# A change to a kernel

A Trainium2 kernel in Tile. Each change is traced through the code before it is run; then its result is given, and at the end why.

## The inputs

From the reference program:

~~~python
D_MODEL = 2048
BATCH = 1
SEQ = 512
DEPTH = 1
CHUNK = 64
PLE_DIM = 256
EPS = 1e-6
A_HEADS = 8
A_HEAD_DIM = 128
A_WIDTH = A_HEADS * A_HEAD_DIM
IDX_HEADS = 16
IDX_DIM = 64
TOPK_MAX = 256
R_HEADS = 8
R_KEY_DIM = 128
R_VAL_DIM = 128
R_WIDTH = R_HEADS * R_VAL_DIM
ROPE_BASE = 10000.0
N_BUCKETS = 32
MAX_DISTANCE = 128
SPLITS = (A_WIDTH, A_WIDTH, A_WIDTH, A_WIDTH,
          IDX_HEADS * IDX_DIM, IDX_DIM, IDX_HEADS,
          R_HEADS * R_KEY_DIM, R_HEADS * R_KEY_DIM,
          R_WIDTH, R_WIDTH,
          D_MODEL, D_MODEL)
IN_WIDTH = int(sum(SPLITS))
SPLIT_POINTS = tuple(int(s) for s in np.cumsum(SPLITS)[:-1])
kernel_name = 'hybrid_dsa_retention_gated_block'
_drawn_inputs = setup_inputs
def setup_inputs(seed: int = 0) -> dict:
    key = jax.random.key(seed)
    ks = jax.random.split(key, 14)
    f32 = jnp.float32
    x = jax.random.normal(ks[0], (BATCH, SEQ, D_MODEL), f32)
    p = jax.random.normal(ks[1], (DEPTH, BATCH, SEQ, PLE_DIM), f32)
    offsets = jax.random.randint(ks[2], (BATCH, 1), 0, 64) * CHUNK
    positions = (offsets + jnp.arange(SEQ)[None, :]).astype(jnp.int32)
    w_in = jax.random.normal(ks[3], (DEPTH, D_MODEL, IN_WIDTH), f32) * D_MODEL ** -0.5
    norm_gain = 1.0 + 0.02 * jax.random.normal(ks[4], (DEPTH, D_MODEL), f32)
    w_a_out = jax.random.normal(ks[5], (DEPTH, A_WIDTH, D_MODEL), f32) * A_WIDTH ** -0.5
    w_b_out = jax.random.normal(ks[6], (DEPTH, R_WIDTH, D_MODEL), f32) * R_WIDTH ** -0.5
    w_o = jax.random.normal(ks[7], (DEPTH, D_MODEL, D_MODEL), f32) * D_MODEL ** -0.5
    ret_gn_gain = 1.0 + 0.02 * jax.random.normal(ks[8], (DEPTH, R_WIDTH), f32)
    w_ple = jax.random.normal(ks[9], (DEPTH, PLE_DIM, D_MODEL), f32) * PLE_DIM ** -0.5
    w_ple_gate = jax.random.normal(ks[10], (DEPTH, D_MODEL, D_MODEL), f32) * D_MODEL ** -0.5
    rel_bias = 0.5 * jax.random.normal(ks[11], (N_BUCKETS, A_HEADS), f32)
    final_gain = 1.0 + 0.02 * jax.random.normal(ks[12], (D_MODEL,), f32)
    return {'x': x, 'p': p, 'positions': positions, 'w_in': w_in, 'norm_gain': norm_gain,
            'w_a_out': w_a_out, 'w_b_out': w_b_out, 'w_o': w_o, 'ret_gn_gain': ret_gn_gain,
            'w_ple': w_ple, 'w_ple_gate': w_ple_gate, 'rel_bias': rel_bias,
            'final_gain': final_gain}
def setup_inputs(seed=0):
    import zlib
    import numpy as np
    out = dict(_drawn_inputs(seed))
    spreads = {}
    factors = {'norm_gain': 4.383, 'ret_gn_gain': 8.0, 'rel_bias': 3.247, 'final_gain': 2.908}
    for name, (base, spread) in spreads.items():
        noise = np.random.default_rng([zlib.crc32(name.encode()), seed]).standard_normal(out[name].shape)
        drawn = base * np.exp(spread * noise) if base else spread * noise
        out[name] = __import__('jax').numpy.asarray(drawn.astype(out[name].dtype))
    for name, factor in factors.items():
        out[name] = (out[name] * factor).astype(out[name].dtype)
    return out
~~~

## The kernel

This version passes the check below. Parts that the changes do not touch are left out, as marked.

~~~python
import collections
import contextlib
import heapq
import math
import concourse.bass as bass
import concourse.tile as tile
from concourse import mybir
from concourse.expressions import RuntimeValue
F32 = mybir.dt.float32
F32R = mybir.dt.float32r
BF = mybir.dt.bfloat16
F16 = mybir.dt.float16
# ... lines 13 to 15 left out
OP = mybir.AluOpType
L = 512
D = 2048
KT = D // 128
NH = 8
NT = L // 128
EPS = 1e-6
NEG = -1e30
TOFF = [0, 128, 384, 768]
# ... lines 25 to 33 left out
    fast = False
# ... lines 35 to 39 left out
class Fast:
    fast = True
    dt = F16
    w = 2.0 ** 13
    x = 2.0 ** 4
    a = m = r = 2.0 ** 3
    p = 2.0 ** 7
# ... lines 47 to 53 stand in the diff
SCALE_Q, SCALE_K, SCALE_V, SCALE_P = 128.0 ** -0.5 * 2.0 ** 7, 2.0 ** 3, 2.0 ** 3, 2.0 ** 14
# ... lines 55 to 61 stand in the diff
    fast = cfg.fast
    un_x, un_a, un_m, un_r, un_p = (1.0 / (cfg.w * v) for v in (cfg.x, cfg.a, cfg.m, cfg.r, cfg.p))
    with contextlib.ExitStack() as ctx:
        cp = ctx.enter_context(tc.tile_pool(name="consts", bufs=1))
        up = ctx.enter_context(tc.tile_pool(name="slots", bufs=cfg.u_bufs))
        vp = ctx.enter_context(tc.tile_pool(name="halves", bufs=cfg.v_bufs)) if fast else None
        bp = ctx.enter_context(tc.tile_pool(name="big", bufs=cfg.big_bufs))
        wp = ctx.enter_context(tc.tile_pool(name="weights", bufs=cfg.w_bufs))
        sm = ctx.enter_context(tc.tile_pool(name="small", bufs=8))
        pp = ctx.enter_context(tc.tile_pool(name="psum", bufs=8, space=bass.MemoryType.PSUM))
        dp = ctx.enter_context(tc.tile_pool(name="dram", bufs=1, space=bass.MemoryType.DRAM))
        if MANUAL:
            ctx.enter_context(tc.manual_schedule())
        def U(name, dt=F32):
            return up.tile([128, L], dt, name=name, tag="u")
        def V2(name):
            return vp.tile([128, 2 * L], F16, name=name, tag="v")
# ... lines 79 to 83 left out
        def B(name, dt=F32):
            return bp.tile([128, 1280], dt, name=name, tag="b")
# ... lines 86 to 90 left out
        def S(name, n):
            return sm.tile([128, n], F32, name=name, tag=f"s{n}")
# ... lines 93 to 106 left out
        def low_part(l, src, h, gain=None, checked=False):
# ... lines 108 to 118 left out
                dve.scalar_tensor_tensor(o, x, scale, y, op0=OP.mult, op1=OP.mult)
        raws = []
        units = []
        loaded = {}
# ... lines 123 to 129 stand in the diff
        def block(src, chunks, cols=128):
            ids, k0 = [], 0
            for nk in chunks:
                ids.append(len(units))
                units.append((raw(src, k0, nk, cols), None, nk, cols))
                k0 += nk
            return ids
        def block_pair(s1, s2):
            b11, b12, b21, b22 = (s1, 0), (s2, 0), (s1, 8), (s2, 8)
            first = len(units)
            t = raw(*b12, 8, 128, b22)
            w11, w21, w22 = (raw(*b, 8, 128) for b in (b11, b21, b22))
# ... lines 142 to 161 stand in the diff
            w11, w21, w22 = ([raw(s, k + o, 2, 512) for k in ks] for s, o in ((s1, 0), (s1, 8), (s2, 8)))
            s = [raw(s1, k, 2, 512, (s2, k)) for k in ks]
            in_big.update(t)
            first = len(units)
            for r, plus in ((t, (s1, 0)), (w11, None), (w21, None), (t, (s1, 8)), (w22, None), (t, None), (s, None)):
                units.extend((r[n], plus and (plus[0], plus[1] + k), 2, 512) for n, k in enumerate(ks))
# ... lines 168 to 170 left out
        def add_block(r, b):
            src, k0 = b
            _, _, nk, cols, _ = raws[r]
            pool.dma_start(out=view(raw_tiles[r], nk, cols), in_=src[:, k0:k0 + nk, :], accum_op=OP.add)
        def load_to(n):
            need = max((u[0] for u in units[:n]), default=-1) + 1
# ... lines 177 to 183 stand in the diff
                else:
                    t = wp.tile([128, 8, 128], F32, name="wraw", tag="wraw", bufs=cfg.raw_bufs)
                sp.dma_start(view(t, nk, cols), src[:, k0:k0 + nk, :])
                raw_tiles[i] = t
                if plus is not None:
                    later(12 if i in in_big else 0, lambda i=i, plus=plus: add_block(i, plus))
                state["raw"] += 1
        def split_to(n, lag=None):
            lag = lag or state["lag"]
            while state["split"] < min(n, len(units)):
                i = state["split"]
                load_to(i + 1)
                r, plus, nk, cols = units[i]
                if r in unfinished:
                    unfinished[r]()
                raw = view(raw_tiles[r], nk, cols)
# ... lines 200 to 225 left out
        todo = collections.deque()
        bg = collections.deque()
        waiting = collections.deque()
        soon = []
        tick = [0, 0]
        def later(n, f):
            if n <= 0:
                return f()
            tick[1] += 1
            heapq.heappush(soon, (tick[0] + n, tick[1], f))
        def step():
# ... lines 237 to 242 left out
            elif bg and not waiting and (tick[0] % state["rate"] == 0 or state["owed"]):
# ... lines 244 to 251 left out
        def gemms(jobs, ahead=None, order=None, each=None, apart=0):
            pss = [P(j[4]) for j in jobs]
            seqs = [ksteps(j[0]) for j in jobs]
            late = order is not None
# ... lines 256 to 284 left out
        ALL = slice(0, L)
        def gemm(ids, parts, name, c=ALL, order=None, each=None):
            return gemms([(ids, slice(0, 128), parts, c, name)], order=order, each=each)[0]
        LO, HI = slice(0, 256), slice(256, 512)
        PRODUCTS = ("s3", "a11", "a12", "s4", "s2", "a22", "s1")
        VALUE_PRODUCTS = ("s3", "a11", "a12", "s2", "s4", "a22", "s1")
        RUNS = [(n, part) for part, ns in enumerate(((0, 1), (0, 1), (2, 3), (2, 3, 4), (4, 5), (5, 6), (6,)))
                for n in ns]
# ... lines 293 to 308 stand in the diff
            def minus_both(t, x, y):
                dve.scalar_tensor_tensor(t, x, -1.0, y, op0=OP.mult, op1=OP.subtract)
            add, sub = dve.tensor_add, dve.tensor_sub
            f_q, f_pv, f_r = (add, minus_both, sub) if turned else (sub, sub, add)
            def last():
# ... lines 314 to 334 stand in the diff
            }
            banks = (v, p, q, r, p, v, p)
            runs = [(n, part, range(nk)) for n, part in RUNS]
            early = 4
            if late:
                runs[0:early] = [(n, part, ks) for ks in (range(7), (7,)) for n, part, _ in runs[0:early]]
            ended = [0] * 7
            count = 0
# ... lines 343 to 353 stand in the diff
                w, c = loaded[i][part], (ALL, LO)[part]
# ... lines 355 to 365 stand in the diff
                        pe.matmul(o[:, co], w[:, k], src, start=(n < 4 and begin and k == 0 and j == 0),
                                  stop=(ended[n] == 2 * nk), skip_group_check=True)
                    count += 1
                    if count % (16 // nk) == 0:
                        step()
                if ended[n] == 2 * nk and n in after:
                    after[n]()
        def combos(lo, hi, name, keep=None, by=1.0, checked=False):
            X = {n: [None] * 8 for n in PRODUCTS}
            T = {}
            def parts(n, k, src, sign=1.0):
# ... lines 377 to 448 left out
            def sums(k):
# ... lines 450 to 455 left out
            def one(k, i):
# ... lines 457 to 459 left out
                elif i == 1:
                    sums(k)
                    parts("s3", k, T[k][1][:, LO])
                elif i == 2:
                    parts("s1", k, T[k][0][:, LO])
                    parts("s2", k, T[k][0][:, HI])
                else:
                    parts("s4", k, T.pop(k)[1][:, HI])
# ... lines 468 to 474 stand in the diff
            def views(ns, k):
                return V_[ns, k].rearrange("p (j i c) -> p i j c", j=2, i=2)
            def high(ns, k, src, sign):
                if not fast:
                    for j, n in enumerate(ns):
# ... lines 480 to 486 stand in the diff
            def low(ns, k, src, sign):
                by = None if sign * gain == 1.0 else sign * gain
                if not fast:
                    for j, n in enumerate(ns):
                        low_part(X[n][k][:, HI], src[:, (LO, HI)[j]], X[n][k][:, LO], by, True)
# ... lines 492 to 508 left out
            return X, one
        K8 = (8, 8)
        col = lambda g, m: w_in[g + m]
        AQ, AK, AZ, IQ, RQ, RK, RZ, GA, GB = 0, 8, 16, 24, 32, 40, 48, 56, 72
        u_ik = block(w_ik, (1,) * 4 + (2,) * 6, 512)
# ... lines 514 to 552 stand in the diff
        u_ep = [block_pair(w_gate[m], w_gate[m + 1]) for m in range(cfg.me, MF, 2)]
        u_t = block(w_gt[0], (2,) * 3 + (1,) * 10, 512), block(w_pt[0], (1, 1), 512)
        in_raws.update(u_t[0][3:3 + IN_RAWS])
        g_sb = cp.tile([128, 40], F32, name="g_sb")
        act.dma_start(g_sb, gains)
        ng, fg, gn = g_sb[:, 0:16], g_sb[:, 16:32], g_sb[:, 32:40]
# ... lines 559 to 580 left out
        cs = cp.tile([128, 130], F32, name="cs")
# ... lines 582 to 587 left out
        def rms_acc(src, k, c=ALL):
# ... lines 589 to 598 left out
        ps_w = P("ps_warm")
# ... lines 600 to 607 left out
        def rstd_nat(name, ts=range(NT)):
# ... lines 609 to 616 left out
        def bcast(r, name, ts=range(NT)):
# ... lines 618 to 668 left out
        act.activation(kraw, ps_ikw, AF.Copy, scale=un_x)
        ix = [iq_split(ps) for ps in ps_iqs[0:2]] + [[]]
        later(12, lambda i=ix[2]: i.extend(iq_split(ps_iqs[2])))
# ... lines 672 to 947 left out
        banks = [(t, tuple(range(8 * t + g, 8 * t + g + n))) for t, n in reversed(tuple(enumerate((4, 2, 1, 1))))
                 for g in range(0, 8, n)]
        for n in range(0, len(banks), 4):
# ... lines 951 to 953 left out
            bg.append(lambda run=run: waiting.append(run))
        n_behind[0] += len(bg)
        def split(src, name, lag=0, gain=None, checked=True, to_slot=False):
            h, l = pair(U(name)) if to_slot and fast else both(name + "h", name + "l")
            if isinstance(gain, float) and gain == 1.0:
                gain = None
            later(lag, lambda: act.activation(h, src, AF.Copy, scale=1.0 if gain is None else gain))
            later(lag and lag + 1, lambda: low_part(l, src, h, gain, checked))
            return h, l
# ... lines 963 to 971 left out
        def values(ids, n, each=lambda s: None):
# ... lines 973 to 992 left out
        yd, bd, zd, qd, kd = (dp.tile([NH, 128, L], F32, name=n) for n in ("yd", "bd", "zd", "qd", "kd"))
# ... lines 994 to 1017 left out
            def part(n, src, c, scale, checked=True):
                def high():
                    t = V2("r" + n)
                    E[n] = t[:, 0:c], t[:, c:2 * c]
                    act.activation(E[n][0], src()[:, 0:c], AF.Copy, scale=scale)
                def low():
                    low_part(E[n][1], src()[:, 0:c], E[n][0], scale, checked)
                return high, low
# ... lines 1026 to 1167 left out
        for i in range(2):
            def each(s, i=i):
                if i:
                    x_load(s)
                    if fast and s == KT - 2:
                        split_to(u_av[0][0] + AHEAD)
# ... lines 1174 to 1203 left out
        def values_pair(ids):
            banks = {}
            E = {}
            def copy(n, b):
                E[n] = [U(n) for _ in range(2)]
                for j in range(2):
                    act.activation(E[n][j], banks[b][j], AF.Copy)
            def out(f, b, n, i, half, at=(0, 0), *rest):
                for j in range(2):
                    later(at[j], lambda j=j: value_out(i, 2 * half + j, f, banks[b][j], E[n][j], *(rest or ((2, 3, 10),))))
# ... lines 1214 to 1252 left out
        sgb, sga, mbs = (dp.tile([16, 128, L], F32, name=n) for n in ("sgb", "sga", "mbs"))
# ... lines 1254 to 1259 left out
        def gate_pair(ids, finish, compact=False):
            if state["banks"] and not fast:
                for n in ROUNDS_AT:
                    later(n, late_round)
            t = B("go")
            outs = [t[:, 0:512], t[:, 512:1024]]
            have = [0, 0]
            def done(c0, c1, i, q, f=dve.tensor_add):
                o = outs[i]
                f(o[:, q], c0, c1)
                have[i] += 1
                if have[i] == 2:
                    later(1, lambda: finish(i, o))
            gemm_pair(ids, Xh, done, compact=compact and fast)
        def to(dst, func):
            def finish(i, o):
# ... lines 1276 to 1281 stand in the diff
            state["rate"] = 1 << 30
        for h in range(NH):
            if fast and h == MASKS_FROM:
                state["rate"] = MASK_RATE
            if state["rate"] == BG_RATES[2]:
                later(38, lambda: hold(True))
                later(64, lambda: hold(False))
            if fast:
# ... lines 1290 to 1318 stand in the diff
                    hl, s = both("qk", "qkl"), (SCALE_Q, SCALE_K)[i] * un_x
                    qk_parts[h, i] = hl
                    act.activation(hl[0], o, AF.Copy, scale=s)
                    later(QK_LOW[i], lambda: low_part(hl[1], o, hl[0], s, True))
# ... lines 1323 to 1326 left out
            gate_pair(u_qk[h], qk_out, True)
        def az_pair(n):
            gate_pair(u_az[n], to(zd[2 * n:2 * n + 2], AF.Silu), True)
        if not fast:
            for n in range(NH // 2):
                rz_pair(n, 16 if n else 0)
# ... lines 1333 to 1338 stand in the diff
            hc = slice(128 * (h % 4), 128 * (h % 4) + 128)
            E = {}
            mx = S("mx", 4)
            sums = S("sums", 4)
# ... lines 1343 to 1362 left out
            def parts(n):
                E[n + "s"] = split_wide(E[n], n)
            def logits(t):
# ... lines 1366 to 1371 left out
                elif t:
                    three(ps[:, :ln], E["aqs"], E["aks"], tok(t), slice(0, ln))
                else:
                    pe.matmul(ps[:, :ln], E["aq"][:, tok(t)], E["ak"][:, 0:ln], start=True, stop=True)
# ... lines 1376 to 1388 stand in the diff
                    dve.reciprocal(E["ri"], sums)
                for t in ts:
                    lg = E["bm"][:, TOFF[t]:TOFF[t] + 128 * (t + 1)]
                    act.activation(lg, lg, AF.Copy, scale=E["ri"][:, t:t + 1])
            def turn(i):
# ... lines 1394 to 1442 left out
            def gate(i):
                if i == 0:
                    E["z"] = U("z")
                    sp.dma_start(E["z"], zd[h])
                elif i == 1:
                    if fast:
                        mul_scaled(E["z"], E["po"], E["z"], 1.0 / (SCALE_V * SCALE_P))
                    else:
                        dve.tensor_mul(E["z"], E["z"], E["oT"])
# ... lines 1452 to 1465 stand in the diff
                steps += [(n + 4, lambda i=i: low(i)) for i, n in enumerate(P_TURN)]
                steps += [(n, lambda i=i: outs(i)) for i, n in enumerate(P_OUTS)]
                return steps + [(P_OUTS[-1] + 3, lambda: gate(1))], lambda: gate(2)
            steps = [(-18, loads)] + [(-5, lambda: parts("aq")), (-4, lambda: parts("ak"))] + [(1, mask)]
            steps += [(2 * i, lambda i=i: values_load(i)) for i in range(7)]
            steps += [(n, lambda t=t: logits(t)) for t, n in enumerate((6, 7, 8, 9))]
            steps += [(10, exps), (13, normalize), (15, lambda: gate(0))]
            at = TURN
            steps += [(at, lambda i=i: turn(i)) for i in range(3)]
            steps += [(at + n, lambda i=i: high(i)) for i, n in enumerate((1, 1, 1))]
            steps += [(at + n, lambda i=i: low(i)) for i, n in enumerate((2, 2, 2))]
# ... lines 1477 to 1503 stand in the diff
            if n == NH // 2 - 1:
                while bg or waiting:
                    bg.popleft()() if bg else bias_banks(waiting.popleft())
                todo.extend([late_round] * len(late_rounds))
                for h in range(NH):
                    later(4 + 3 * h, lambda h=h: b_load(h))
                heads = [attention_head(h) for h in range(NH)]
# ... lines 1511 to 1576 stand in the diff
        def r_split(m):
            rparts[m] = split(rt[m], "r", 1, gain=cfg.r)
        for m in range(8):
            if m < 5 and not fast:
                x2 = B("x2")
# ... lines 1582 to 1587 left out
            have = []
            def done(c0, c1, i, q, xc=xc, m=m, have=have):
                have.append(i)
                if fast and len(have) == 4 and m < 7:
                    for n in range(2):
                        later(R_AT[n], lambda n=n: r_split(m + 8 * n))
                for v in (c0, c1):
                    if fast:
                        dve.scalar_tensor_tensor(xc[i][:, q], v, un_m, xc[i][:, q], op0=OP.mult, op1=OP.add)
                    else:
                        dve.tensor_add(xc[i][:, q], xc[i][:, q], v)
# ... lines 1599 to 1607 left out
        todo.extend([lambda k=k: r_split(k) for k in (R_ORDER[14:] if fast else R_ORDER)])
# ... lines 1609 to 1649 left out
        def finish_pair(n, s):
            y = ypair[n]
            def mul():
                dve.tensor_mul(s[:, BOTH], y[:, BOTH], s[:, BOTH])
            def own():
                for i in range(2):
                    residual(2 * n + i)
            def add():
                if fast:
                    for i in range(2):
                        dve.tensor_add(half(y, i), rt[2 * n + i], half(s, i))
                else:
                    dve.tensor_add(y[:, BOTH], y[:, BOTH], s[:, BOTH])
# ... lines 1663 to 1666 left out
            def sums():
# ... lines 1668 to 1678 left out
        for m in range(cfg.me):
# ... lines 1680 to 1682 left out
            pg = gemm(u_e[m], rparts, "ps_pg", order=R_ORDER if m == 0 else None,
                      each=split_second if fast and m == 0 else None)
# ... lines 1685 to 1688 left out
        def gate_e(n, ids):
            s = B("go")
            have = [0, 0]
            def done(c0, c1, i, q):
                dve.tensor_add(half(s, i)[:, q], c0, c1)
                have[i] += 1
                if have[i] == 2:
                    later(1, lambda: act.activation(half(s, i), half(s, i), AF.Sigmoid, scale=un_r))
                    if i:
                        later(1, lambda: finish_pair(n, s))
# ... lines 1699 to 1704 left out
        def y_load(m):
            if m < 6:
                ys[m] = U("y")
                sp.dma_start(ys[m], half(ysd[m // 2], m % 2))
            elif m % 2 == 0:
                t = ypair[m // 2] = B("y2")
                sp.dma_start(t[:, BOTH], ysd[m // 2])
                ys[m], ys[m + 1] = half(t, 0), half(t, 1)
# ... lines 1713 to 1737 left out
        todo.extend([lambda j=j: residual(MF + j) for j in range(4)])
        todo.extend([None] * 4 + [b_rms, None, None, turn_r])
        def wide(ids, parts, pss, ms, natural, steps=None, ahead=AHEAD):
# ... lines 1741 to 1787 left out
            e = cp.tile([128, STATS], I32, name="exps")
# ... lines 1789 to 1806 left out
        sg = [U("sg") for _ in range(4)]
# ... lines 1808 to 1823 left out
        for j in range(4):
# ... lines 1825 to 1830 left out
            pw = P("ps_pw")
# ... lines 1832 to 1848 left out
        todo.extend([lambda m=m: (a_out(m), a_out(m + 1)) for m in range(0, 16, 2)])
# ... lines 1850 to 1917 left out
LAST_LOWS = 44, 100, 15, 22
QUERIES = 18
TURN = 22
# ... lines 1921 to 1930 stand in the diff
              ("vd", 0): 40, ("vd", 1): 45}
KEYS_AT = 30, 31
COMPACT = True, False, True
# ... lines 1934 to 1947 stand in the diff
       17, 18, 19, 20, 21, 22, 23, 24, 25, 26, 27, 28, 29, 30, 31]
def _layout(x, p, positions, w_in, norm_gain, w_a_out, w_b_out, w_o, ret_gn_gain,
            w_ple, w_ple_gate, rel_bias, final_gain):
    import numpy as np
    f32 = np.float32
    def tiles(w, c=128):
        k, n = w.shape
        return np.ascontiguousarray(w.reshape(k // 128, 128, n // c, c).transpose(2, 1, 0, 3))
# ... lines 1956 to 1964 left out
    o["w_in"] = np.concatenate([tiles(w[:, a:b]) for a, b in
                                ((0, 2048), (3072, 5120), (5200, 7248), (8272, 13392))])
    o["w_v"] = tiles(w[:, 2048:3072], 512)
    rv = w[:, 7248:8272].reshape(D, 2, 512)
    for i in range(2):
        o[f"w_r{i}"] = tiles(rv[:, i, :RV[i]], RV[i])[0]
    o["w_ik"] = np.ascontiguousarray(
# ... lines 1972 to 1978 stand in the diff
    o["w_gate"] = tiles(np.asarray(w_ple_gate)[0])
    o["w_gt"] = tiles(np.asarray(w_ple_gate)[0][:, 1536:], 512)
    o["w_pt"] = tiles(np.asarray(w_ple)[0][:, 1536:], 512)
    o["fgb"] = np.ascontiguousarray(np.broadcast_to(np.asarray(final_gain)[None, 1536:], (128, 512)))
    tab = np.asarray(rel_bias)
    t = np.zeros((128, 66), f32)
# ... lines 1985 to 2015 left out
    return np.concatenate([np.concatenate([rows(y), rows(ya)], axis=1), yb])[None]
def kernel(**inputs):
# ... lines 2018 to 2022 left out
    args = [nc.dram_tensor(n, a.shape, mybir.dt.from_np(a.dtype), kind="ExternalInput").ap()
            for n, a in arrays.items()]
    for n, shape in OUTS.items():
        args.append(nc.dram_tensor(n, shape, F32, kind="ExternalOutput").ap())
    with tile.TileContext(nc) as tc:
        with tc.tile_pool(name="flag", bufs=1) as fp:
            flag = fp.tile([1, 1], I32, name="flag")
# ... lines 2030 to 2033 left out
    return _assemble(*(np.asarray(r.results[0][n]) for n in OUTS))
~~~

## The check

Each version is built for the chip and then run in the instruction-level simulator with its race detector on. The run must end, and the outputs must be finite and agree with the reference within bounds. A version can fail by a data race, a semaphore race, a deadlock, NaN or inf, wrong values, a read of memory that it has not written, or a refusal by the build. The simulator fills memory that was never written with NaN and refuses most reads of bytes that still belong to an earlier tile. Tile gives a tile its slot at its first write; tiles of one tag take their slots in the order in which the code first writes them, while other ready work may be reordered; a deadlock over slots is found when the kernel is built. The race detector takes semaphore waits and drains, with what follows from them, as order. Queue order serves between TensorE's matmuls and transposes, except in the row-tile case below; on another engine it does not order a compute instruction's write after an earlier compute instruction's read, whatever the distance. It also counts as data races, when nothing orders them, two engines on one PSUM bank and 32-partition quadrant, reads included; two matmuls from different row tiles of one tiling mode into one bank and quadrant; and two Pool instructions in which different Q7 cores both read or both write the same 16 partitions, the cores being counted from each operand's start partition. A wait on an engine's compute instruction covers its earlier compute instructions. Most reads of SBUF or PSUM bytes last written under another tensor's name are refused, padding included.

## Change 1, to the kernel above

~~~diff
--- before.py
+++ after.py
@@ -47,7 +47,7 @@
     u_bufs, v_bufs, big_bufs, w_bufs, raw_bufs = 28, 44, 5, 3, 7
     x_away = 0
     me = 2
-STATS = 704
+STATS = 736
 INDEX_Q = 2.0 ** -12
 INDEX_K = 2.0 ** 6
 LOGITS = 2.0 ** 10
@@ -55,7 +55,7 @@
 EXP_LOW, EXP_HIGH = 124, 134
 RET_QK, RET_V, RET_AT, RET_S = 2.0 ** 3, 2.0 ** 3, 2.0 ** -4, 2.0 ** -9
 RET_Y = 2.0 ** 5
-def block_kernel(tc, flag, cfg, xT, pT, posb, posq, w_in, w_v, w_r0, w_r1, w_ik, w_a, w_b, w_o, w_ple, w_gate,
+def block_kernel(tc, flag, cfg, xT, pT, posb, posq, w_in, w_v, w_r0, w_r1, w_ik, w_a, w_b, w_ad, w_bd, w_o, w_ple, w_gate,
                  w_gt, w_pt, fgb, tab, gains, cst, dec, out, out_a, out_b):
     nc = tc.nc
     pe, dve, act, pool, sp = nc.tensor, nc.vector, nc.scalar, nc.gpsimd, nc.sync
@@ -123,7 +123,7 @@
         raw_tiles = {}
         unfinished = {}
         state = {"raw": 0, "split": 0, "rate": BG_RATE, "hold": False, "owed": False, "banks": False, "turn": False, "lag": 1}
-        in_raws, in_big, added, narrow_raws = set(), set(), set(), set()
+        in_raws, in_big, added = set(), set(), set()
         def raw(src, k0, nk, cols, plus=None):
             raws.append((src, k0, nk, cols, plus))
             return len(raws) - 1
@@ -142,20 +142,6 @@
             for r, plus in ((t, b11), (w11, b12), (w21, None), (w22, None), (t, w21), (t, None), (w11, None)):
                 units.append((r, plus, 8, 128))
             return list(range(first, first + 7))
-        def narrow_pair(s1, s2):
-            blocks = {"t": (s2, 0), "w11": (s1, 0), "w21": (s1, 4), "w22": (s2, 4)}
-            made = {}
-            def ready(n):
-                if n not in made:
-                    made[n] = raw(*blocks[n], 4, 128, blocks["w22"] if n == "t" else None)
-                    narrow_raws.add(made[n])
-            def unit(n, plus):
-                ready(n)
-                units.append((made[n], made[plus] if plus in made else blocks.get(plus), 4, 128))
-                return len(units) - 1
-            blocks["b11"], blocks["b12"] = blocks["w11"], blocks["t"]
-            return [(lambda n=n: ready(n), lambda n=n, plus=plus: unit(n, plus)) for n, plus in
-                    (("t", "b11"), ("w11", "b12"), ("w21", None), ("w22", None), ("t", "w21"), ("t", None), ("w11", None))]
         def block_wide_pair(s1, s2):
             ks = range(0, 8, 2)
             t = [raw(s2, k, 2, 512, (s2, k + 8)) for k in ks]
@@ -177,7 +163,7 @@
             while state["raw"] < need:
                 i = state["raw"]
                 src, k0, nk, cols, plus = raws[i]
-                if nk * cols <= L and (i < 4 or i in narrow_raws):
+                if nk * cols <= L and i < 4:
                     t = U("wraw4").rearrange("p (a c) -> p a c", c=128)
                 elif i in in_big:
                     t = B("wt").rearrange("p (a c) -> p a c", c=128)
@@ -293,16 +279,22 @@
         RUNS = [(n, part % 2) for n, part in RUNS]
         SPLIT_AT = {0: 3, 2: 4, 3: 4, 4: 5, 7: 6, 8: 7, 10: 8, 12: 9}
         LOAD_AT = (0, 2, 4, 6, 8, 10, 12)
-        def gemm_pair(ids, X, done, late=False, turned=False, nk=8, more=None, compact=False):
+        def gemm_pair(ids, X, done, late=False, turned=False, nk=8, compact=False, double=False):
             p, v, q, r = (P("ps_" + n) for n in ("p", "v", "q", "r"))
             E = {}
+            halves_of = []
+            halved = compact and not double
             def copy(n, src):
-                E[n] = U(n)
-                cs = LO if compact else ALL
-                act.activation(E[n][:, cs], src[:, cs], AF.Copy)
+                if not halved:
+                    E[n] = U(n)
+                    return act.activation(E[n], src, AF.Copy)
+                if n in ("pv", "e2"):
+                    halves_of.append(U(n))
+                E[n] = halves_of[-1][:, HI if n in ("e1", "e3") else LO]
+                act.activation(E[n], src[:, LO], AF.Copy)
             def out(f, x, y, i, c):
                 if compact:
-                    return done(x[:, LO], y[:, LO], i, c, f)
+                    return done(x[:, LO] if halved else x, y, i, c, f)
                 t = U("e_t")
                 f(t, x, y)
                 done(t[:, LO], t[:, HI], i, c)
@@ -314,21 +306,10 @@
                 copy("e3", p)
                 out(f_pv, p, E["pv"], 1, HI)
                 out(f_r, r, E["e3"], 1, LO)
-            def first():
-                if turned:
-                    E["e1"] = U("e1")
-                    act.activation(E["e1"][:, LO], p[:, LO], AF.Copy)
-                else:
-                    copy("e1", p)
-            def second():
-                if turned:
-                    done(q[:, LO], E["e1"][:, LO], 0, LO)
-                else:
-                    out(f_q, q, E["e1"], 0, LO)
             after = {
                 0: lambda: copy("pv", v),
-                1: first,
-                2: second,
+                1: lambda: copy("e1", p),
+                2: lambda: out(f_q, q, E["e1"], 0, LO),
                 4: lambda: copy("e2", p),
                 5: lambda: out(f_q, v, E["e2"], 0, HI),
                 6: last,
@@ -343,11 +324,9 @@
             for at, (n, part, ks) in enumerate(runs):
                 at = max(at - early, 0) if late else at
                 i, o = ids[n], banks[n]
-                if more is not None:
-                    more(at)
-                elif at in SPLIT_AT and not (late and at == 2):
+                if at in SPLIT_AT and not (late and at == 2):
                     split_to(ids[0] + SPLIT_AT[at], (1 if state["turn"] else 5) if at == 2 else 1)
-                if at in LOAD_AT and more is None:
+                if at in LOAD_AT:
                     load_to(ids[LOAD_AT.index(at)] + AHEAD + LOADS)
                 if waiting and state["banks"] and 4 <= at <= 9:
                     bias_banks(waiting.popleft())
@@ -355,11 +334,12 @@
                 begin = ended[n] == 0
                 for k in ks:
                     ended[n] += 1
-                    x = X[PRODUCTS[n]][k]
+                    x = X[PRODUCTS[n]][k % 4 if double else k]
+                    to = (LO, HI)[k // 4] if double else LO
                     if turned and isinstance(x, tuple):
-                        moving = [(LO, v) for v in x[:2 - part]]
+                        moving = [(to, v) for v in x[:2 - part]]
                     elif compact:
-                        moving = [(LO, x[:, v]) for v in (LO, HI)[:2 - part]]
+                        moving = [(to, x[:, v]) for v in (LO, HI)[:2 - part]]
                     else:
                         moving = [(c, x[:, c])]
                     for j, (co, src) in enumerate(moving):
@@ -468,7 +448,7 @@
                     parts("a22", k, hi(k)[:, HI])
             return X, fast_one if fast else one
         X_STEPS = 4
-        def residual_sums(raw, parts, name="r", gain=cfg.r, nk=8):
+        def residual_sums(raw, parts, name="r", gain=cfg.r, nk=8, slot=None):
             X = {n: [None] * 8 for n in PRODUCTS}
             T = {}
             V_ = {}
@@ -480,7 +460,7 @@
                         t = X[n][k] = U(name + n, F32R)
                         act.activation(t[:, LO], src[:, (LO, HI)[j]], AF.Copy, scale=sign * gain)
                     return
-                t = V_[ns, k] = V2(name + ns[0])
+                t = V_[ns, k] = slot(ns, k) if slot else V2(name + ns[0])
                 act.activation(views(ns, k)[:, 0], src.rearrange("p (j c) -> p j c", j=2), AF.Copy, scale=sign * gain)
                 for j, n in enumerate(ns):
                     X[n][k] = t[:, L * j:L * j + L]
@@ -514,39 +494,33 @@
         u_iq = [None] * 3 + [block(col(IQ, m), K8) for m in range(3, 8)]
         u_rv = [block(w, (2,) * 8, n) for w, n in zip((w_r0, w_r1), RV)]
         u_av = block_wide_pair(w_v[0], w_v[1])
-        u_r, u_g = [], []
-        for h in range(NH):
-            u_r.append(block_pair(col(RQ, h), col(RK, h)))
-            for n in (2 * h, 2 * h + 1):
+        u_r, u_g, u_rz, u_qk, u_az = [], {}, {}, {}, {}
+        def third(h):
+            return ("rz", h - RZ_FROM) if fast and h >= RZ_FROM else ("g", 2 * h + 1)
+        def make(kind, n):
+            if kind == "g":
                 g, m = ((GB, 2 * n), (GA, 2 * n - 16))[n >= 8]
-                u_g.append(block_pair(col(g, m), col(g, m + 1)))
-        u_rz, u_qk, u_az = {}, {}, {}
-        for kind, n in SECOND if fast else FIRST_RZ:
-            if kind == "rz":
+                u_g[n] = block_pair(col(g, m), col(g, m + 1))
+            elif kind == "rz":
                 u_rz[n] = block_pair(col(RZ, 2 * n), col(RZ, 2 * n + 1))
             elif kind == "qk":
                 u_qk[n] = block_pair(col(AQ, n), col(AK, n))
             else:
                 u_az[n] = block_pair(col(AZ, 2 * n), col(AZ, 2 * n + 1))
-        narrow, u_wa = NARROW if fast else (), {}
-        u_wb, u_wn = [], {m: [] for m in narrow}
-        to_make = collections.deque((m, f) for m in narrow for f in narrow_pair(w_a[m], w_a[m + 8]))
-        for n in range(3):
-            u_wb.append(block(w_b[n], (8,)))
-        for n in range(1, 16):
-            for at in NARROW_AT if fast else ():
-                if at // 8 == n - 1:
-                    for _, f in list(to_make)[:LOOK]:
-                        f[0]()
-                    m, f = to_make.popleft()
-                    u_wn[m].append(f[1]())
-            if n < 14:
-                u_wb.append(block(w_b[n + 2], (8,)))
-            else:
-                u_wa[8 * (n - 14)] = block(w_a[8 * (n - 14)], (8,))
-        assert not to_make
+        for h in range(NH):
+            u_r.append(block_pair(col(RQ, h), col(RK, h)))
+            make("g", 2 * h)
+            make(*third(h))
+        for kind, n in SECOND if fast else FIRST_RZ:
+            make(kind, n)
+        doubled = (DOUBLE_A, DOUBLE_B) if fast else ((), ())
         PAIRED = [m + 8 * i for m in range(8) for i in range(2)]
-        u_wa.update((m, block(w_a[m], (8,))) for m in PAIRED if m % 8 not in narrow and m not in u_wa)
+        b_plain = [m for m in (PAIRED if fast else range(16)) if m % 8 // 2 not in doubled[1]]
+        a_plain = [m for m in PAIRED if m % 8 // 2 not in doubled[0]]
+        u_wb = [block(w_b[m], (8,)) for m in b_plain]
+        u_bd = [block_pair(w_bd[2 * n], w_bd[2 * n + 1]) for n in range(len(doubled[1]))]
+        u_ad = [block_pair(w_ad[2 * n], w_ad[2 * n + 1]) for n in range(len(doubled[0]))]
+        u_wa = {m: block(w_a[m], (8,)) for m in a_plain}
         u_d = [block_pair(w_o[m], w_o[m + 8]) for m in range(8)]
         u_p = [block(w_ple[:, 8 * q:8 * q + 8], (8,)) for q in range(MF // 4)]
         u_e = [block(w_gate[m], K8) for m in range(cfg.me)]
@@ -1276,6 +1250,22 @@
                 act.activation(o, o, func, scale=un_x)
                 later(2 if fast else 0, lambda: act.dma_start(dst[i], o))
             return finish
+        def rz_pair(n, again):
+            y = B("y2")
+            def b_out(i, o):
+                act.activation(o, o, AF.Silu, scale=un_x)
+                ov = o.rearrange("p (t i c) -> p t i c", t=4, i=4)
+                v = y[:, L * i:L * i + L].rearrange("p (i t c) -> p t i c", i=4, t=4)
+                pool.tensor_mul(ov, ov, v)
+                pool.dma_start(out=bd[2 * n + i], in_=o)
+            def y_load():
+                for i in range(2):
+                    sp.dma_start(y[:, L * i:L * i + L], yd[2 * n + i])
+            later(again, y_load)
+            gate_pair(u_rz[n], b_out, True)
+        def g_pair(n, compact):
+            d, m = ((sgb, 2 * n), (sga, 2 * n - 16))[n >= 8]
+            gate_pair(u_g[n], to(d[m:m + 2], AF.Sigmoid), compact)
         if fast:
             while len(bg) > n_behind[0]:
                 late_rounds.extend(halves[bg.popleft()])
@@ -1290,29 +1280,18 @@
                 for n in ROUNDS_IN_HEAD if h else ():
                     later(n, late_round)
             gate_pair(u_r[h], retention(h), COMPACT[0])
-            for n in (2 * h, 2 * h + 1):
-                d, m = ((sgb, 2 * n), (sga, 2 * n - 16))[n >= 8]
-                state["turn"] = fast and n == 2 * h
-                state["banks"] = fast and n > 2 * h
-                gate_pair(u_g[n], to(d[m:m + 2], AF.Sigmoid), COMPACT[1 + n % 2])
+            for i, (kind, n) in enumerate((("g", 2 * h), third(h))):
+                state["turn"] = fast and i == 0
+                state["banks"] = fast and i == 1
+                if kind == "g":
+                    g_pair(n, COMPACT[1 + i])
+                else:
+                    rz_pair(n, 0)
                 state["banks"] = False
         if not fast:
             state["rate"] = BG_RATES[4]
             state["banks"] = True
         qk_parts = {}
-        def rz_pair(n, again):
-            y = B("y2")
-            def b_out(i, o):
-                act.activation(o, o, AF.Silu, scale=un_x)
-                ov = o.rearrange("p (t i c) -> p t i c", t=4, i=4)
-                v = y[:, L * i:L * i + L].rearrange("p (i t c) -> p t i c", i=4, t=4)
-                pool.tensor_mul(ov, ov, v)
-                pool.dma_start(out=bd[2 * n + i], in_=o)
-            def y_load():
-                for i in range(2):
-                    sp.dma_start(y[:, L * i:L * i + L], yd[2 * n + i])
-            later(again, y_load)
-            gate_pair(u_rz[n], b_out, True)
         def qk_pair(h):
             def qk_out(i, o):
                 if fast:
@@ -1333,6 +1312,7 @@
             for h in range(NH):
                 qk_pair(h)
         aparts, az = [None] * NH, [None] * NH
+        bparts, braw = [None] * NH, [None] * NH
         Xa, a_sums = residual_sums(az, aparts, "a", cfg.a, 4)
         av = []
         def attention_head(h):
@@ -1376,13 +1356,14 @@
                 lg = E["bm"][:, TOFF[t]:TOFF[t] + ln]
                 dve.tensor_tensor_reduce(out=lg, in0=ps[:, :ln], in1=lg, scale=1.0, scalar=-3e38,
                                          op0=OP.add, op1=OP.max, accum_out=mx[:, t:t + 1])
-            def exps():
-                nm = S("nm", 4)
+            def exps(ts=range(NT)):
                 by = 1.0 / LOGITS if fast else 1.0
-                dve.tensor_scalar(nm, mx, -by, None, op0=OP.mult)
-                for t in range(NT):
+                if ts[0] == 0:
+                    E["nm"] = S("nm", 4)
+                    dve.tensor_scalar(E["nm"], mx, -by, None, op0=OP.mult)
+                for t in ts:
                     lg = E["bm"][:, TOFF[t]:TOFF[t] + 128 * (t + 1)]
-                    act.activation(lg, lg, AF.Exp, bias=nm[:, t:t + 1], scale=by, accum_out=sums[:, t:t + 1])
+                    act.activation(lg, lg, AF.Exp, bias=E["nm"][:, t:t + 1], scale=by, accum_out=sums[:, t:t + 1])
             def normalize(ts=range(NT)):
                 if ts[0] == 0:
                     E["ri"] = S("ri", 4)
@@ -1452,14 +1433,14 @@
                 else:
                     n = A_ORDER.index(h)
                     az[n], aparts[n] = E["z"], split(E["z"], "a", gain=cfg.a)
-                    if h % 2 and narrow:
-                        for at, i in (A_SUMS if not fast else A_SUMS_PAIRS if h < NH - 2 else A_SUMS_LAST):
+                    if h % 2 and fast:
+                        for at, i in A_SUMS if h < NH - 1 else A_SUMS_LAST:
                             later(at, lambda i=i: a_sums(h // 2, i))
             if fast:
                 steps = [(P_LOAD, loads), (0, mask)]
                 steps += [(2 * i, lambda i=i: values_load(i)) for i in range(NT)]
                 steps += [(n, lambda t=t: logits(t)) for t, n in enumerate(P_LOGITS)]
-                steps += [(P_EXPS, exps), (P_Z, lambda: gate(0))]
+                steps += [(n, lambda t=t: exps((t,))) for t, n in enumerate(P_EXPS)] + [(P_Z, lambda: gate(0))]
                 steps += [(n, lambda t=t: normalize((t,))) for t, n in enumerate(P_NORMALIZE)]
                 steps += [(n, lambda i=i: turn(i)) for i, n in enumerate(P_TURN)]
                 steps += [(n + 1, lambda i=i: high(i)) for i, n in enumerate(P_TURN)]
@@ -1477,27 +1458,49 @@
             steps += [(at + n, lambda i=i: outs(i)) for i, n in enumerate(OUTS_AT)]
             steps += [(at + OUTS_AT[3] + 2, lambda: gate(1)), (at + OUTS_AT[3] + 3, lambda: gate(2))]
             return steps
-        bparts = []
+        b_big = {}
+        def b_slot(ns, k):
+            if k not in B_BIG:
+                return pair_slot(U("bs")) if k in B_SLOTS else V2("bs")
+            if k not in b_big:
+                b_big[k] = B("bs").bitcast(F16)
+            n = 1024 * (ns[0] == "s1")
+            return b_big[k][:, n:n + 1024]
+        def pair_slot(t):
+            return t.bitcast(F16)
+        Xb, b_sums = residual_sums(braw, bparts, "b", 1.0, 4, b_slot)
         def b_load(h):
             t = U("bk")
             sp.dma_start(t, bd[h])
-            later(B_SPLIT, lambda: bparts.append(split(t, "b", 1, gn[:, h:h + 1], to_slot=True)))
+            n = A_ORDER.index(h)
+            def part():
+                if fast:
+                    act.activation(t, t, AF.Copy, scale=gn[:, h:h + 1])
+                    braw[n] = t
+                    bparts[n] = split(t, "b", 2, to_slot=True)
+                else:
+                    bparts[n] = split(t, "b", 1, gn[:, h:h + 1])
+                if fast and h % 2:
+                    for at, i in B_SUMS:
+                        later(at, lambda i=i: b_sums(h // 2, i))
+            later(B_SPLIT if fast else 25, part)
         if fast:
             while bg or waiting:
                 bg.popleft()() if bg else bias_banks(waiting.popleft())
             todo.extend([late_round] * len(late_rounds))
             for h in range(NH):
                 own, end = attention_head(h)
-                slow = HEADS_AT + HEAD_STEPS * h >= 56 * len(SECOND)
                 for n, f in own:
-                    later(HEADS_AT + HEAD_STEPS * h + (n // 2 + 6 if slow and n > 0 else n), f)
-                later(HEADS_AT + HEAD_STEPS * h + (own[-1][0] // 2 + 8 if slow else own[-1][0] + 10), end)
-                later(56 * len(SECOND) + B_LOADS_AT + B_LOADS_BY * h, lambda h=h: b_load(h))
+                    later(HEADS_AT + HEAD_STEPS * h + n, f)
+                later(HEADS_AT + HEAD_STEPS * h + P_END, end)
+                later(56 * len(SECOND) + B_LOADS[h], lambda h=h: b_load(h))
             for kind, n in SECOND:
                 if kind == "rz":
                     rz_pair(n, 0)
                 elif kind == "qk":
                     qk_pair(n)
+                elif kind == "g":
+                    g_pair(n, True)
                 else:
                     az_pair(n)
         for n in () if fast else range(NH // 2):
@@ -1511,66 +1514,80 @@
                 later(38, heads[0].pop(0)[1])
             az_pair(n)
         gates = collections.deque()
-        def gate_load(m):
-            if m < 16:
+        def gate_load(j):
+            if j < len(b_plain):
                 gates.append(U("sg"))
-                sp.dma_start(gates[-1], sgb[m])
+                sp.dma_start(gates[-1], sgb[b_plain[j]])
         gate_load(0)
         gate_load(1)
         for h in () if fast else range(NH):
             for n, f in heads[h]:
                 later(max(n + HEAD * h + 10, 0), f)
-        def project_b(m):
-            gate_load(m + 2)
-            ahead, each = None, None
-            if narrow:
-                i = u_wb[m][0]
-                ids = [u[0] for u in u_wb + [u_wa[n] for n in PAIRED if n in u_wa]]
-                ahead = ids[m + 2] + 1 - i
-                def each(s, m=m):
-                    if 8 * m + s in NARROW_AT:
-                        split_to(state["split"] + 1)
-            pw = gemms([(u_wb[m], slice(0, 128), bparts, ALL, "ps_w")], ahead=ahead, each=each)[0]
+        def project_b(j):
+            gate_load(j + 2)
+            pw = gemm(u_wb[j], bparts, "ps_w")
             s = gates.popleft()
             dve.tensor_mul(s, pw, s)
-            later(4, lambda: sp.dma_start(mbs[m], s))
-        for m in range(16):
-            project_b(m)
+            later(4, lambda: sp.dma_start(mbs[b_plain[j]], s))
+        def project_double(ids, X, q, gate, finish):
+            tiles = [[2 * q + 8 * i + t for t in range(2)] for i in range(2)]
+            g = {}
+            def load(i):
+                for m in tiles[i]:
+                    g[m] = U("sg")
+                    sp.dma_start(g[m], gate[m])
+            later(12, lambda: load(0))
+            later(24, lambda: load(1))
+            o = [B("wd")[:, 0:1024].rearrange("p (t c) -> p t c", t=2) for _ in range(2)]
+            have = [0, 0]
+            def halves_(v):
+                return v.rearrange("p (t c) -> p t c", t=2)
+            def mul(i, t):
+                m = tiles[i][t]
+                dve.tensor_mul(o[i][:, t], o[i][:, t], g[m])
+                finish(m, o[i][:, t])
+            def done(x, y, i, c, f):
+                f(o[i][:, :, c], halves_(x), halves_(y))
+                have[i] += 1
+                if have[i] == 2:
+                    for t in range(2):
+                        later(2 + 2 * t, lambda t=t: mul(i, t))
+            gemm_pair(ids, X, done, turned=True, compact=True, double=True)
+        for j in range(len(b_plain)):
+            project_b(j)
+        for ids, q in zip(u_bd, doubled[1]):
+            project_double(ids, Xb, q, sgb, lambda m, o: later(2, lambda: act.dma_start(mbs[m], o)))
         merged = {}
         Xm, x_step = combos(lambda k: merged[k], lambda k: merged[k + 8], "m", by=cfg.m * un_a, checked=True)
-        for m in PAIRED:
-            if m in narrow:
-                gate = []
-                for n in (m, m + 8):
-                    t = B("sm")
-                    gate.append(t[:, 0:512])
-                    merged[n] = t[:, 512:1024]
-                    sp.dma_start(gate[-1], sga[n])
-                    sp.dma_start(merged[n], mbs[n])
-                have, pw = [0, 0], [U("wa"), U("wa")]
-                def done(c0, c1, i, q, m=m, have=have, pw=pw, gate=gate):
-                    dve.tensor_add(pw[i][:, q], c0, c1)
-                    have[i] += 1
-                    if have[i] == 2:
-                        o = merged[m + 8 * i]
-                        dve.tensor_mul(pw[i], pw[i], gate[i])
-                        dve.tensor_add(o, o, pw[i])
-                gemm_pair(u_wn[m], Xa, done, turned=True, nk=4, more=lambda at: None)
-            elif m - 8 not in narrow:
-                t = B("sm")
-                s, o = t[:, 0:512], t[:, 512:1024]
-                sp.dma_start(s, sga[m])
+        def x_steps_of(k, gap):
+            for i in (0, 1, 2, 3) if fast else (1, 0, 2, 3):
+                todo.extend([lambda k=k, i=i: x_step(k, i)] + [None] * gap)
+        def merge(m, o):
+            merged[m] = o
+            pool.dma_start(out=o, in_=mbs[m], accum_op=OP.add)
+        for ids, q in zip(u_ad, doubled[0]):
+            project_double(ids, Xa, q, sga, merge)
+            todo.extend([None] * 10)
+            for k in (2 * q, 2 * q + 1):
+                x_steps_of(k, 2)
+        for m in a_plain:
+            t = B("sm")
+            s, o = t[:, 0:512], t[:, 512:1024]
+            sp.dma_start(s, sga[m])
+            away = fast and m % 8 < MERGE_FROM
+            if not away:
                 sp.dma_start(o, mbs[m])
                 merged[m] = o
-                pw = gemm(u_wa[m], aparts, "ps_w")
-                dve.tensor_mul(s, pw, s)
+            pw = gemm(u_wa[m], aparts, "ps_w")
+            dve.tensor_mul(s, pw, s)
+            if away:
+                merge(m, s)
+            else:
                 dve.tensor_add(o, o, s)
             if m >= 8:
-                k = m - 8
-                gap = X_AFTER if k + 1 in narrow else X_BEHIND if k in narrow else (0, 0)
-                todo.extend([None] * gap[0])
-                for i in (0, 1, 2, 3) if fast else (1, 0, 2, 3):
-                    todo.extend([lambda k=k, i=i: x_step(k, i)] + [None] * gap[1])
+                if away:
+                    todo.extend([None] * 4)
+                x_steps_of(m - 8, 0)
         rt = {}
         rparts = [None] * 16
         pparts = []
@@ -1921,10 +1938,8 @@
 OUTS_AT = (7, 7, 9, 9)
 X_AFTER, X_BEHIND = (5, 1), (2, 1)
 LOOK = 3
-A_SUMS, A_SUMS_LAST = ((6, 0), (8, 2), (10, 3)), ((2, 0), (3, 2), (4, 3))
+A_SUMS, A_SUMS_LAST = ((16, 0), (24, 2), (32, 3)), ((16, 0), (24, 2), (32, 3))
 A_ORDER = (0, 2, 4, 6, 1, 3, 5, 7)
-NARROW = (1, 3)
-NARROW_AT = (22, 25, 35, 38, 48, 51, 61, 64, 74, 77, 87, 90, 100, 103)
 SCORES = 44
 ROTATE_AT = (0, 3, 5, 7), (8, 9, 11, 13)
 RET_SPLITS = {("k", 0): 16, ("k", 1): 21, ("q", 0): 18, ("q", 1): 24, ("v", 0): 26, ("v", 1): 37,
@@ -1934,14 +1949,18 @@
 ROUNDS_AT = 19, 44
 ROUNDS_IN_HEAD = 5, 15, 34, 64, 92, 106, 124, 150
 MASKS_FROM, MASK_RATE = 1, 5
-SECOND = [v for n in range(4) for v in (("rz", n), ("qk", 2 * n), ("az", n), ("qk", 2 * n + 1))]
+RZ_FROM = 5
+SECOND = (("qk", 0), ("az", 0), ("qk", 1), ("qk", 2), ("az", 1), ("qk", 3), ("rz", 3), ("qk", 4),
+          ("az", 2), ("qk", 5), ("qk", 6), ("az", 3), ("qk", 7), ("g", 11), ("g", 13), ("g", 15))
 FIRST_RZ = [("rz", n) for n in range(4)] + [("qk", h) for h in range(8)] + [("az", n) for n in range(4)]
-HEADS_AT, HEAD_STEPS = 118, 112
-P_LOAD, P_LOGITS, P_EXPS, P_NORMALIZE, P_Z = -40, (8, 10, 12, 14), 18, (36, 38, 40, 42), 56
-P_TURN, P_OUTS = (64, 66, 68), (78, 80, 82, 84)
-A_SUMS_PAIRS = (16, 0), (24, 2), (32, 3)
-B_LOADS_AT, B_LOADS_BY, B_SPLIT = -56, 6, 14
+HEADS_AT, HEAD_STEPS = 74, 102
+P_LOAD, P_LOGITS, P_EXPS, P_NORMALIZE, P_Z = -30, (10, 12, 14, 16), (20, 22, 24, 26), (36, 38, 40, 42), 70
+P_TURN, P_OUTS, P_END = (60, 62, 64), (82, 84, 86, 88), 100
+B_LOADS, B_SPLIT, B_SUMS = (-104, -98, -86, -80, -68, -62, -50, -44), 14, ((10, 0), (16, 2), (22, 3))
+B_BIG, B_SLOTS = (0, 1), (2,)
 QK_LOW = 5, 9
+DOUBLE_A, DOUBLE_B = (0,), (1, 2, 3)
+MERGE_FROM = 6
 THR = [None, -90, -63, -45, -31, -22, -15, -11, -7, -6, -5, -4, -3, -2, -1, 0,
        1, 2, 3, 4, 5, 6, 7, 8, 12, 16, 23, 32, 46, 64, 91]
 ROW = [15, 14, 13, 12, 11, 10, 9, 8, 7, 6, 5, 4, 3, 2, 1, 0,
@@ -1972,7 +1991,11 @@
         np.concatenate([w[:, 5120:5200], rv[:, 0, RV[0]:], rv[:, 1, RV[1]:], w[:, 4096:4480]],
                        axis=1).reshape(KT, 128, 512).transpose(1, 0, 2))
     o["w_a"] = np.ascontiguousarray(tiles(np.asarray(w_a_out)[0])[:, :, A_ORDER])
-    o["w_b"] = tiles(np.asarray(w_b_out)[0])
+    o["w_b"] = np.ascontiguousarray(tiles(np.asarray(w_b_out)[0])[:, :, A_ORDER])
+    def doubles(t, qs):
+        t = t.reshape(2, 4, 2, 128, 2, 4, 128).transpose(1, 0, 3, 4, 2, 5, 6).reshape(4, 2, 128, 16, 128)
+        return np.ascontiguousarray(t[list(qs)].reshape(-1, 128, 16, 128))
+    o["w_ad"], o["w_bd"] = doubles(o["w_a"], DOUBLE_A), doubles(o["w_b"], DOUBLE_B)
     o["w_o"] = tiles(np.asarray(w_o)[0])
     o["w_ple"] = np.ascontiguousarray(
         np.asarray(w_ple)[0].reshape(2, 128, 16, 128).transpose(1, 2, 0, 3).reshape(128, 32, 128))
~~~

### Trace

**Step 1, inventory.**
- `STATS` 704→736 widens `exps`.
- `w_ad`, `w_bd` are new DRAM arguments.
- `narrow_pair` and `narrow_raws` go.
- `gemm_pair` gains `double` and packs half copies (tag `u`, banks p, v, q, r).
- `residual_sums` gains `slot`.
- Unit creation is reordered: `third`, `make`, `u_bd`, `u_ad`.
- `rz_pair` moves up and `g_pair` is new. Heads 5 to 7 run rz as their third pair.
- `exps` is split per t.
- `A_SUMS` changes. `Xb`, `b_slot` are new and `b_load` is changed (tags `u`, `v`, `b`).
- Projections use `project_double` (tag `b`) and `merge` (Pool accumulating DMA).
- Constants and layout of `w_b`, `w_ad`, `w_bd` change.

**Step 2, packed copies.** `halved` holds for compact and not double. "pv" takes a new U and its LO; "e1" takes HI of the same one; "e2" takes LO of a second, "e3" its HI. Uses: product 2 reads e1, 5 reads e2, 6 reads e3 and pv. pv shares with e1 only, in disjoint halves, so nothing is overwritten. `done(x[:, LO] if halved else x, y, ...)` then has 256 against 256 columns.

**Step 3, removed `first`/`second`.** Turned compact calls used `done(q[:, LO], E["e1"][:, LO], 0, LO)` with the default add. Now `f_q` is `add` when turned. Same operation. The turned calls printed now are those in `project_double`, and they are double.

**Step 4, double matmuls.** With nk=8, k=0..3 use `X[..][0..3]` into LO, k=4..7 use the same X into HI. Does the single start harm HI? Start is on k=0, j=0 for n<4 and clears the bits of the whole 2 KiB bank (the Trainium skill's PSUM page), so k=4's first write into HI overwrites and later ones add. Products 4, 5 and 6 have no start and accumulate in p, v, p across both halves. `ended` reaches 16 = 2*8. Copies here are whole U tiles.

**Step 5, weights.** `doubles` views m as (i, q, t) with m = 8i+2q+t, and K as (2,4). After the transpose the K index is 8*khalf + 4*t + k4. `block_pair` takes chunks (s,0) and (s,8), that is khalf, and inside a block `k // 4` is t. `tiles = 2*q + 8*i + t` agrees. `w_bd` has 3*2 sources and `w_ad` 2. The three indices 2n, 2n+1 stay in range.

**Step 6, output shapes.** `o[i][:, :, c]` is [128,2,256]; `halves_(x)` of 512 columns is [128,2,256]. One PSUM input, one SBUF input on DVE: legal. The gates are loaded at ticks 12 and 24 of a 56-tick pair. Each `mul` follows its side's second `done`, after product 5 at the earliest, beyond those loads.

**Step 7, head order.** `w_b` rows are now in `A_ORDER`, and `bparts[n]` with n = `A_ORDER.index(h)` matches. Heads 2k and 2k+1 land at k and k+4, so `b_sums(h // 2, i)` at odd h has both. Last: load 896-44=852, part 866, high 868, low 869, sums 876, 882, 888. The plain b gemms begin at 896. The slow path also fills `bparts[n]`.

**Step 8, gain.** `t` is scaled in place by gn, and both `braw` and `bparts` come from it, with `Xb` gain 1.0. The scales agree.

**Step 9, rz and gates.** Does any gate go missing? Even n all run in the heads, odd 1,3,5,7,9 at h=0..4, and 11, 13, 15 at the end of `SECOND`. rz 0,1,2 run at h=5,6,7, and rz 3 in `SECOND`. rz 2 reads yd[4], yd[5] during head 7; head 5's retention began more than 300 ticks earlier. Its exact store tick is left out. rz 3 reads yd[6], yd[7] at tick 336 of `SECOND`. Unit creation and use follow the same loops.

**Step 10, attention timing.** Logits for head h start at 84+102h: 84, 186, 288, 390, 492, 594, 696, 798. The qk pairs end at 56, 168, 224, 336, 448, 560, 616, 728. The tightest is head 1: its low part comes about 1+9 ticks after 168, at 178, before 186. z reads at 144, 348, 552, 756 follow az ends at 112, 280, 504, 672. `exps((0,))` at 20 follows the last logits at 16, so `mx` is full. Normalization at 36 follows the last exp at 26.

**Step 11, b slots.** Each k asks for two groups of 1024 half words. For k=0,1 one B holds 2560, used as [0,1024) and [1024,2048). Whether the two groups differ in `ns[0] == "s1"` is in left-out lines. A U bitcast holds exactly 1024, and V2 holds 1024.

**Step 12, `b` tag, five slots.** Around tick 850: bs0, bs1, head 7's bm, its pt, and an earlier go being stored make five at most. In double B: bs0, bs1, two wd, and one next wd, again five; the earlier wds are freed by their stores, which wait on nothing later.

**Step 13, `b` tag while merging.** After double A, two wd live on until the x steps of k=0,1. The queue gives 10 empty ticks, then steps at 11,14,17,20 and 23,26,29,32. If a plain gemm is eight ticks, as the removed `8 * m + s` indicates, sm for m=2, 10, 3 fill the five slots. The sixth, m=11, is requested after tick 24, and its `tensor_mul` comes after tick 32. The last step reading a wd is at 32 at the latest. So DVE reaches the readers before it waits on that tile: no cycle, though the margin is nil and step bodies are partly hidden. Weight loads behind it on SP wait too, but splits use loads issued ahead. The next request, m=4, finds the second wd free. m=12 needs sm2, released by steps at 39 to 42, ahead of its multiplication at 48.

**Step 14, merge.** `merge` sets `merged[m]` 2 or 4 ticks after the last `done`, before step 11. The Pool DMA accumulates F32 in place on the multiplied tile. The skill's DMA page wants earlier accesses of those bytes waited for; Tile orders the DVE write, the mbs store and the x step by tile and DRAM dependences. mbs 0,1,8,9 are stored 4 ticks after their plain gemms. For m%8 in 6,7, `sp.dma_start(o, mbs[m])` still fills o.

**Step 15, space.** `exps` and `stats` each grow by 128 bytes; other pools keep their sizes. The total cannot be formed. Whether 736 columns match the number of checks is left out; growth in checked lows is what the constant serves. Live tiles of tag `u` fall by packing and rise with `braw` and two bs.

**Step 16, weighing.** No fault is established. The main doubt is a slot cycle on tag `b` in step 13, then hidden U/V lifetimes, which would show as a deadlock in the build. The riskiest new access is the accumulating DMA into `o`, closed by `todo.extend([None] * 10)` before `x_steps_of`, together with Tile's dependence on the tile. The forecast is a pass.

Verdict before the run: it passes the check (chance of passing: 72 in 100).

### Result

The version read memory that it had not written, or went out of bounds.

~~~text
RuntimeError: Attempt to read data for psum tensor ps_p_17241 (id: 428) accessed memory that's potentially conflicting with
  - ps_pw_16992 (line 87, 
~~~

## Trying a fix

The message says that a read through `ps_p_17241` meets bytes that still belong to `ps_pw_16992`. In `gemm_pair`, a turned call whose operands are tuples moves both parts into `to`, which is `LO` when `double` is false. Product 1 thus writes only `p[:, LO]`, and product 2 only `q[:, LO]`. The removed `first` and `second` read only those halves; `copy("e1", p)` now reads all of `p` whenever `halved` is false, and `out` would then read all of `q`. The caller is in a left-out line, likely the `u_ep` gate, whose `done` takes no `f` and so cannot be compact. Step 3 overlooked such turned plain calls. Both reads have to be narrowed where `turned` holds without `compact`. Zeroing `HI` would only add work. Double calls write both halves and stay whole; compact ones already read `LO`.

~~~diff
--- before.py
+++ after.py
@@ -288,5 +288,6 @@
                 if not halved:
                     E[n] = U(n)
-                    return act.activation(E[n], src, AF.Copy)
+                    cs = LO if turned and not compact and n == "e1" else ALL
+                    return act.activation(E[n][:, cs], src[:, cs], AF.Copy)
                 if n in ("pv", "e2"):
                     halves_of.append(U(n))
@@ -310,5 +311,6 @@
                 0: lambda: copy("pv", v),
                 1: lambda: copy("e1", p),
-                2: lambda: out(f_q, q, E["e1"], 0, LO),
+                2: lambda: (done(q[:, LO], E["e1"][:, LO], 0, LO) if turned and not compact
+                            else out(f_q, q, E["e1"], 0, LO)),
                 4: lambda: copy("e2", p),
                 5: lambda: out(f_q, v, E["e2"], 0, HI),
~~~

Plain turned calls again read exactly the 256 columns that products 1 and 2 wrote, as in the passing version, with the default add. Product 4 later fills all of `p` before `e2` copies it. No tile is added; one `e_t` per such call goes. Double and packed paths are unchanged. The risk left is a second fault that this stop hid: the final part of the kernel, the `STATS` width, or values from the new projections. A pass is the likelier end. Chance of passing: 85 in 100.

The patched version passed the check.

The run confirms that narrowing both reads clears the refusal and that no second fault lay behind it; the patched version was not run on a chip. The patch cures the fault. It adds no order and gives up none of the packed or double paths. That the caller is the `u_ep` gate, that its operands for products 1 and 2 are tuples, and that product 4 fills all of `p`, are inferred, since those lines are left out. The pass bears out the fault itself, because the patch alters only calls that are `turned` and not `compact`.

## Why change 1 failed

The deciding rule is the stated check: most reads of SBUF or PSUM bytes last written under another tensor's name are refused. Before the change, the `turned` branches of `first` and `second` kept to `[:, LO]`.

A chip would be harmed too (not run). The Trainium skill's PSUM page says that `first_mm` clears bits and not data, so the stale half would be added into a result through `t[:, HI]`.

The trace in hindsight. Step 3 went wrong. It says "Same operation", which compares only the arithmetic function, `add`, and not the columns read. It also says "Turned compact calls used" the removed form, but `first` and `second` tested `turned` alone, and the removed call `gemm_pair(u_wn[m], Xa, done, turned=True, nk=4, more=lambda at: None)` was turned without `compact`. Its sentence on the turned calls printed now is true, but it does not cover the calls in left-out lines.

The branch `if turned and isinstance(x, tuple)` does not test `compact`, so it also serves `turned` calls without `compact`. The printed `done(c0, c1, i, q)` of `gate_e` and the `done` of the `w_o` loop take no `f`, which shows that non-compact pairs remain. Step 4 traced only the double form, where `to` reaches HI. Step 2 checked only the halved copies.

Step 16's ranking of slot cycles first missed this. Step 5's "three indices 2n, 2n+1" should read three values of n, giving six sources; its conclusion stands.

To carry over. When a special case that reads half a PSUM bank is merged into a general one, follow each mode of the matmul loop and compare the columns it writes with the columns the copy and the combine now read.
